# One trunk layer with pooling, bidirectional RWKV scan and routed experts

A Trainium2 kernel in raw Bass, and a series of changes to it. Each change is traced through the code, then its result is given.

The kernel runs a prompt block and a sample block of 128 tokens each through modulation, pooling, a bidirectional RWKV scan, an output projection and a mixture of 32 experts. The sync engine streams weight chunks into the slots of `ring`, the tensor engine multiplies into eight PSUM banks, and the scalar and vector engines evacuate and combine the results. In the scan each group `g` stands for a direction `d` and a pair of tiles `tp`, and its four blocks `i` are the heads of that pair. The expert part is a run-time loop over `n_items` work items, in which `p2` selects tokens, `pw` weights them and its transpose `pwt` is made through `banks[7]`. All order between engines comes from explicit semaphores, whose counts in that loop grow with the pass number `it`.

## The inputs

The reference program's inputs, by name, type and shape:

~~~text
x_prompt: float32 [1, 128, 1024]
x_sample: float32 [1, 128, 1024]
state_fwd: float32 [1, 1, 8, 64, 64]
state_bwd: float32 [1, 1, 8, 64, 64]
c: float32 [1, 1024]
c_ctx: float32 [1024]
w_mod: float32 [1, 1024, 6144]
b_mod: float32 [1, 6144]
norm_mix_w: float32 [1, 1024]
w_in: float32 [1, 1024, 4480]
b_merge: float32 [1, 2048]
pool_w: float32 [1, 4, 128, 128]
pool_scale: float32 [1, 512]
w_pool_out: float32 [1, 512, 1024]
shift_mu: float32 [1, 1920]
decay_w0: float32 [1, 2, 512]
decay_w2: float32 [1, 2, 64, 512]
iclr_a0: float32 [1, 2, 512]
iclr_a2: float32 [1, 2, 64, 512]
gate_w2: float32 [1, 128, 512]
k_k: float32 [1, 512]
k_a: float32 [1, 512]
r_k: float32 [1, 8, 64]
ln_x_w: float32 [1, 512]
ln_x_b: float32 [1, 512]
w_rwkv_out: float32 [1, 512, 1024]
w_o: float32 [1, 1024, 1024]
norm_ffn_w: float32 [1, 1024]
router_w: float32 [1, 1024, 32]
router_b: float32 [1, 32]
expert_w_gu: float32 [1, 32, 1024, 2048]
expert_b_gu: float32 [1, 32, 2048]
expert_w_down: float32 [1, 32, 1024, 1024]
expert_b_down: float32 [1, 32, 1024]
norm_final_w: float32 [1024]
~~~

## The kernel

This version passes the check below. Parts that the changes do not touch are left out, as marked.

~~~python
import concourse.bass as bass
from concourse import mybir
from contextlib import ExitStack
F32 = mybir.dt.float32
I32 = mybir.dt.int32
U32 = mybir.dt.uint32
ALU = mybir.AluOpType
ACT = mybir.ActivationFunctionType
AX = mybir.AxisListType
P = 128
D = 1024
T = 128
NS = 2
TT = NS * T
KT = D // P
POOLW = 512
RW = 512
NT = RW // P
HS = 64
GRID_W = 64
RCOLS = 3 * RW + 3 * P
RTILES = RCOLS // P
OFF_M = POOLW + RCOLS
WINDOWS = (2, 4, 8, 16)
NE = 32
FF = 1024
SLOTS = 64
EXTRA = 16
ITEMS = NE + EXTRA + 1
DECAY = 0.6065306597126334
LIMIT = 7.0
ALPHA = 1.702
RMS_EPS = 1e-6
GN_EPS = 1e-5 * HS
RING = 12
FRING = 8
CW = 2048
GU_CHUNKS = KT
DN_CHUNKS = 4
def front_chunks():
    out = [("w_mod", 256 * i, 256) for i in range(8)]
    out += [("w_in", POOLW + 256 * i, 256) for i in range(RTILES // 2)] + [("w_in", OFF_M - P, P)]
    out += [("w_in", 0, 256), ("w_in", 256, 256)]
    out += [("w_mod", 2048 + 256 * i, 256) for i in range(16)]
    out += [("w_in", OFF_M + 256 * i, 256) for i in range(8)]
    out += [("w_pool_out", 512 * i, 512) for i in range(2)]
    out += [("w_rwkv_out", 512 * i, 512) for i in range(2)]
    out += [("w_o", 256 * i, 256) for i in range(4)]
    return out
CHUNKS = front_chunks()
NF = len(CHUNKS)
C_MODA, C_RWKV, C_POOL, C_MODB, C_MERGE, C_POUT, C_ROUT, C_WO = 0, 8, 16, 18, 34, 42, 44, 46
# ... lines 53 to 68 left out
FRONT_USES = [len(range(s, NF, FRING)) for s in range(FRING)] + [0] * (RING - FRING)
def trunk_kernel(nc, A, O, scratch):
    ctx = ExitStack()
    sems = {}
    def S(name):
        if name not in sems:
            sems[name] = ctx.enter_context(nc.semaphore(name))
        return sems[name]
    def sb(name, shape, dt=F32):
        return ctx.enter_context(nc.sbuf_tensor(name, shape, dt))
    ring = sb("ring", [P, RING, CW])
    ident = sb("ident", [P, P])
    ones = sb("ones", [P, P])
# ... lines 82 to 144 left out
    W_M, W_X, W_AT, W_XT = 0, 1, 2, 3
    def kqm(g):
        return ring[:, 8 + g, 0:1024].rearrange("p (i k t) -> p i k t", i=4, k=2)
# ... lines 148 to 192 left out
    banks = [ctx.enter_context(nc.psum_tensor(f"bank{i}", [P, 512], F32)) for i in range(8)]
    def ring_in(c):
        _, _, n = CHUNKS[c]
        rt = min(KT, CW // n)
        return ring[:, c % FRING, 0:rt * n].rearrange("p (k n) -> p k n", k=rt)
    def arrived(eng, c):
        eng.wait_ge(S(f"slot{c % FRING}_full"), 16 * (c // FRING + 1))
    rwv = {n: A[n] for n in ("w_in", "w_mod", "w_pool_out", "w_rwkv_out", "w_o")}
    XB = [(0, 1), (2, 3)]
    PB = [banks[0], banks[5], banks[6], banks[7]]
    CB = [4, 0, 6, 7]
    block = ctx.enter_context(nc.Block())
    @block.sync
    def _(sp):
        sp.dma_start(x[:, 0, :], A["x_prompt"][0]).then_inc(S("x_in"), 16)
        sp.dma_start(x[:, 1, :], A["x_sample"][0]).then_inc(S("x_in"), 16)
        def rows(dst, at, ap, n, s):
            sp.dma_start(dst[at:at + n, :], ap).then_inc(S(s), 16)
        def r128(ap):
            return ap.rearrange("(n p) -> n p", p=P)
        rows(rows_a, 0, r128(A["c_ctx"]), 8, "rows_a_in")
        rows(rows_a, 8, r128(A["c"][0]), 8, "rows_a_in")
        rows(rows_a, 16, r128(A["b_mod"][0]), 48, "rows_a_in")
        rows(rows_a, 64, r128(A["norm_mix_w"][0]), 8, "rows_a_in")
        rows(rows_a, 72, r128(A["norm_ffn_w"][0]), 8, "rows_a_in")
        rows(rows_a, 80, r128(A["b_merge"][0]), 16, "rows_a_in")
        def chunk(c):
            name, c0, n = CHUNKS[c]
            if c >= FRING:
                name_, count = released(c - FRING)
                sp.wait_ge(S(name_), count)
            src = rwv[name][0].rearrange("(k p) n -> p k n", p=P)[:, :, c0:c0 + n]
            sp.dma_start(ring_in(c), src).then_inc(S(f"slot{c % FRING}_full"), 16)
        for c in range(2):
            chunk(c)
        rows(rows_b, 0, r128(A["shift_mu"][0]), 15, "rows_b_in")
        rows(rows_b, 15, r128(A["pool_scale"][0]), 4, "rows_b_in")
        for d in range(2):
            rows(rows_b, 19 + 4 * d, r128(A["iclr_a0"][0, d]), 4, "rows_b_in")
        rows(rows_b, 27, r128(A["k_k"][0]), 4, "rows_b_in")
        rows(rows_b, 31, r128(A["k_a"][0]), 4, "rows_b_in")
        rows(rows_b, 35, A["r_k"][0].rearrange("(n a) c -> n (a c)", a=2), 4, "rows_b_in")
        rows(rows_b, 39, r128(A["ln_x_w"][0]), 4, "rows_b_in")
        rows(rows_b, 43, r128(A["ln_x_b"][0]), 4, "rows_b_in")
        rows(rows_b, 47, r128(A["norm_final_w"]), 8, "rows_b_in")
        for c in range(2, 8):
            chunk(c)
        sp.dma_start(w2, A["decay_w2"][0].rearrange("d l c -> (d l) c")).then_inc(S("lora_in"), 16)
        sp.dma_start(a2, A["iclr_a2"][0].rearrange("d l c -> (d l) c")).then_inc(S("lora_in"), 16)
        sp.dma_start(gw2, A["gate_w2"][0]).then_inc(S("lora_in"), 16)
        sp.dma_start(w0row, A["decay_w0"]).then_inc(S("lora_in"), 16)
        sp.dma_start(poolw, A["pool_w"][0].rearrange("g c d -> c g d")).then_inc(S("poolw_in"), 16)
        for d, n in enumerate(("state_fwd", "state_bwd")):
            for q in range(NT):
                sp.dma_start(s0raw[:, d, q, :].rearrange("v (h k) -> v h k", h=2),
                             A[n][0, 0, 2 * q:2 * q + 2].rearrange("h v k -> v h k")).then_inc(S("state_in"), 16)
        sp.dma_start(rtw[:], A["router_w"][0].rearrange("(k p) e -> p k e", p=P)).then_inc(S("router_in"), 16)
        sp.dma_start(rtb[:], A["router_b"]).then_inc(S("router_in"), 16)
        for c in range(8, NF):
            chunk(c)
        def expert_chunks(e, uses):
            for j in range(RING):
                uses(j)
                if j < GU_CHUNKS:
                    src, dst = A["expert_w_gu"][0][bass.ds(e, 1), j * P:(j + 1) * P, :], ring[:, j, :]
                    src = src.rearrange("o p n -> (o p) n")
                else:
                    r = 2 * P * (j - GU_CHUNKS)
                    src = A["expert_w_down"][0][bass.ds(e, 1), r:r + 2 * P, :].rearrange("o (i p) n -> p (o i) n", i=2)
                    dst = ring[:, j, :].rearrange("p (i n) -> p i n", i=2)
                sp.dma_start(dst, src).then_inc(S(f"slot{j}_full"), 16)
        def first(j):
            if j < FRING:
                name, count = released(max(c for c in range(NF) if c % FRING == j))
                sp.wait_ge(S(name), count)
            elif j == FRING:
                sp.wait_ge(S("y_mm"), 4)
        expert_chunks(0, first)
        sp.wait_ge(S("items_ready"), 1)
        n_items = sp.value_load(item[0:1, ITEMS:ITEMS + 1], min_val=NE, max_val=NE + EXTRA)
        with sp.Fori(1, n_items) as it:
            e = sp.value_load(item[0:1, bass.ds(it, 1)], min_val=0, max_val=NE - 1)
            for_j = lambda j: sp.wait_ge(S("chunk_used"), it * RING + (j + 1 - RING))
            expert_chunks(e, for_j)
        sp.wait_ge(S("stored"), 96)
    @block.gpsimd
    def _(pool):
        g = nc.gpsimd
        n = [0]
        def step(ins):
            n[0] += 1
            ins.then_inc(S("pool_step"), 1)
            pool.wait_ge(S("pool_step"), n[0])
        def signal(ins, name, count):
            ins.then_inc(S(name), 1)
            pool.wait_ge(S(name), count)
        def keep(dst, src, pattern, op, fill, b=0, cm=1):
            step(g.affine_select(out=dst, in_=src, compare_op=op, fill=fill, base=b, pattern=pattern,
                                 channel_multiplier=cm))
        step(g.memset(ident[:], 0.0))
        step(g.memset(ones[:], 1.0))
        keep(ident[:], ident[:], [[-1, P]], ALU.not_equal, 1.0)
        step(g.memset(epsr[:], RMS_EPS))
        step(g.memset(epsg[:], GN_EPS))
        signal(g.memset(rowlo[:], 0.0), "ident_ready", 1)
        keep(low, ones[:], [[-1, P]], ALU.is_gt, 0.0)
        keep(upp[:], ones[:], [[1, P]], ALU.is_gt, 0.0, cm=-1)
        keep(mqr[:, 0, 0, :], ones[:], [[1, P]], ALU.is_gt, 0.0, cm=-1)
        keep(mqr[:, 0, 1, :], ones[:], [[1, P]], ALU.is_ge, 0.0, cm=-1)
        keep(mqr[:, 1, 0, :], ones[:], [[-1, P]], ALU.is_gt, 0.0)
        keep(mqr[:, 1, 1, :], ones[:], [[-1, P]], ALU.is_ge, 0.0)
        step(g.memset(rowlo[0:HS, :], 1.0))
        step(g.memset(bones, 0.0))
        step(g.memset(bmean[:], 0.0))
        for h in range(2):
            step(g.memset(bones[h * HS:(h + 1) * HS, h * HS:(h + 1) * HS], 1.0))
            step(g.memset(bmean[h * HS:(h + 1) * HS, h * HS:(h + 1) * HS], 1.0 / HS))
        for i, w in enumerate(WINDOWS):
            keep(pband[:, i, :], ones[:], [[-1, P]], ALU.is_ge, 0.0, b=w // 2)
            keep(pband[:, i, :], pband[:, i, :], [[1, P]], ALU.is_gt, 0.0, b=w // 2, cm=-1)
        signal(g.memset(base[:], 0.0), "masks_ready", 1)
        for i in range(1, 7):
            m = 2 ** i
            if i >= 3:
                pool.wait_ge(S("bd_used"), i - 1)
            b = bdm[:, i % 2, :]
            bv = b.rearrange("p (n m) -> p n m", m=m)
            keep(bv, ones[:].rearrange("p (n m) -> p n m", m=m), [[-m, P // m], [0, m]], ALU.is_ge, 0.0)
            signal(g.affine_select(out=bv, in_=bv, compare_op=ALU.is_gt, fill=0.0, base=m,
                                   pattern=[[m, P // m], [0, m]], channel_multiplier=-1), "bd_ready", i)
        step(g.iota(iotai[:], [[0, 2], [1, SLOTS]], base=0, channel_multiplier=0))
        step(g.tensor_copy(iota2[:], iotai[:]))
        step(g.iota(iotai[:], [[0, P]], base=0, channel_multiplier=1))
        step(g.tensor_copy(eidx[:], iotai[:]))
        step(g.tensor_copy(iota3[:], iota2[:, 0:3]))
        step(g.iota(item[:, 0:NE], [[1, NE]], base=0, channel_multiplier=0))
        step(g.memset(item[:, NE:ITEMS + 1], 0))
        signal(g.tensor_scalar(thr3[:], iota2[:, 0:3], float(SLOTS), float(SLOTS), ALU.mult, ALU.add), "lists_ready", 1)
        pool.wait_ge(S("grow_ready"), 1)
        pool.dma_start(scratch.rearrange("g s (k p) -> (g s k) p", p=P), grow[:]).then_inc(S("gates_out"), 16)
        pool.wait_ge(S("gates_out"), 16)
        pool.wait_ge(S("y_mm"), 4)
        for gi in range(2):
            if gi:
# ... lines 337 to 344 left out
    def _(pe):
# ... lines 346 to 356 left out
        def mod_chunks(c0, bank, n_ct, done):
            for i in range(n_ct // 2):
                arrived(pe, c0 + i)
                w = ring_in(c0 + i)
                for h in range(2):
                    ct = 2 * i + h
                    for k in range(KT):
                        last = mm(bank[:, 2 * ct:2 * ct + 2], w[:, k, h * P:(h + 1) * P], cvec[:, :, k],
                                  start=(k == 0), stop=(k == KT - 1))
                last.then_inc(S(done), 1)
# ... lines 367 to 417 left out
        MB = [banks[1], banks[4]]
# ... lines 419 to 462 left out
                if 2 * j + d >= 2:
                    pe.wait_ge(S("bk_ready"), 2 * j + d - 1)
                b = banks[2 + d]
                for q in range(NT):
                    last = tr(b[:, q * P:(q + 1) * P], bfin[:, d, q, :], ident[:])
                last.then_inc(S("bk_done"), 1)
        for s in range(NS):
            pe.wait_ge(S("scan_ops_ready"), s + 1)
            pe.wait_ge(S("grow_ready"), 1)
            for g in range(4):
                d, tp = g // 2, g % 2
                if g >= 2:
                    pe.wait_ge(S("a_evac"), 4 * s + g - 1)
                elif s == 1:
                    pe.wait_ge(S("y_evac"), 2)
                    pe.wait_ge(S("state_copied"), 1)
                elif g == 0:
                    pe.wait_ge(S("bk_ready"), 4)
                ba, bat = banks[2 * (g % 2)], banks[2 * (g % 2) + 1]
                for i in range(4):
                    h, q = i // 2, 2 * tp + i % 2
                    r = slice(h * HS, (h + 1) * HS)
                    b, c = (ba, bat)[h], (i % 2) * T
                    mm(b[:, c:c + T], qr[r, d, s, q, 0, :], bt[r, d, s, q, :], start=True, stop=True)
                    last = mm(b[:, 2 * T + c:3 * T + c], bt[r, d, s, q, :], qr[r, d, s, q, 0, :], start=True, stop=True)
                last.then_inc(S("a_mm"), 1)
            for l in range(1, 7):
                for g in range(4):
                    n = 24 * s + 4 * (l - 1) + g
                    if l == 1:
                        pe.wait_ge(S("a_evac"), 4 * s + g + 1)
                    else:
                        pe.wait_ge(S("x_upd"), n - 4 + 1)
                    if n >= 2:
                        pe.wait_ge(S("m_evac"), n - 1)
                    b = banks[4 + g % 2]
                    for i in range(4):
                        last = mm(b[:, i * T:(i + 1) * T], work[:, g, W_AT, i, :], work[:, g, W_X, i, :], start=True, stop=True)
                    last.then_inc(S("m_mm"), 1)
                for g in range(4):
                    n = 24 * s + 4 * (l - 1) + g
                    pe.wait_ge(S("m_evac"), n + 1)
                    if g >= 2:
                        pe.wait_ge(S("x_upd"), n - 2 + 1)
                    bx, bxt = XB[g % 2]
                    for i in range(4):
                        if l < 6:
                            mm(banks[bx][:, i * T:(i + 1) * T], work[:, g, W_XT, i, :], work[:, g, W_M, i, :], start=True, stop=True)
                        last = mm(banks[bxt][:, i * T:(i + 1) * T], work[:, g, W_M, i, :], work[:, g, W_XT, i, :], start=True, stop=True)
                    last.then_inc(S("x_mm"), 1)
            for tp in range(2):
                for d in range(2):
                    g = 2 * d + tp
                    n = 4 * s + 2 * tp + d
                    pe.wait_ge(S("x_upd"), 24 * s + 20 + g + 1)
                    if tp == 0 and d == 0:
                        pe.wait_ge(S("x_upd"), 24 * s + 24)
                    if n % 4:
                        pe.wait_ge(S("kq_evac"), n)
                    for i in range(4):
                        h, q = i // 2, 2 * tp + i % 2
                        r = slice(h * HS, (h + 1) * HS)
                        mm(banks[i // 2][:, (i % 2) * 256:(i % 2 + 1) * 256], kt_[r, d, s, q, :],
                           qr[r, d, s, q, :, :].rearrange("p k t -> p (k t)"), start=True, stop=True)
                        last = mm(banks[(2, 6)[h]][:, (i % 2) * T:(i % 2 + 1) * T], bt[r, d, s, q, :], qr[r, d, s, q, 1, :], start=True, stop=True)
                    last.then_inc(S("kq_mm"), 1)
                    pe.wait_ge(S("kq_evac"), n + 1)
                    for i in range(4):
                        h, q = i // 2, 2 * tp + i % 2
                        r = slice(h * HS, (h + 1) * HS)
                        o = banks[(3, 7)[h]][:, (i % 2) * HS:(i % 2 + 1) * HS]
                        last = mm(o, kqm(g)[:, i, 0, :], vt[:, s, q * P + h * HS:q * P + (h + 1) * HS],
                                  start=True, stop=(s == 0))
                        if s == 1:
                            last = mm(o, qr[r, d, s, q, 0, :], s0t[r, d * NT + q, :], start=False, stop=True)
                    last.then_inc(S("z_mm"), 1)
                    pe.wait_ge(S("z_evac"), n + 1)
                    if n:
                        pe.wait_ge(S("u_evac"), n)
                    for i in range(4):
                        last = mm(banks[4][:, i * HS:(i + 1) * HS], work[:, g, W_XT, i, :], zs[:, d, i, :], start=True, stop=True)
                    last.then_inc(S("u_mm"), 1)
                pe.wait_ge(S("u_evac"), 4 * s + 2 * tp + 2)
                if s or tp:
                    pe.wait_ge(S("y_evac"), 2 * s + tp)
                for qi in range(2):
                    q = 2 * tp + qi
                    for h in range(2):
                        i = 2 * h + qi
                        r = slice(h * HS, (h + 1) * HS)
                        o = banks[5][r, qi * T:(qi + 1) * T]
                        for d in range(2):
                            g = 2 * d + tp
                            mm(o, vt[:, s, q * P + h * HS:q * P + (h + 1) * HS], kqm(g)[:, i, 1, :], start=(d == 0), stop=False)
                            last = mm(o, us[:, g, i, :], work[:, g, W_AT, i, :], start=False, stop=(d == 1 and s == 0))
                        if s == 1:
                            for d in range(2):
                                last = mm(o, s0t[r, d * NT + q, :], qr[r, d, s, q, 1, :], start=False, stop=(d == 1))
                last.then_inc(S("y_mm"), 1)
            if s == 0:
                for d in range(2):
                    for q in range(NT):
                        g, qi = 2 * d + q // 2, q % 2
                        for h in range(2):
                            i = 2 * h + qi
                            r = slice(h * HS, (h + 1) * HS)
                            o = banks[6][r, (d * NT + q) * HS:(d * NT + q + 1) * HS]
                            mm(o, us[:, g, i, :], bkt[:, 0, d, q * P + h * HS:q * P + (h + 1) * HS], start=True, stop=False)
                            last = mm(o, vt[:, s, q * P + h * HS:q * P + (h + 1) * HS], bkt[:, 1, d, q * P + h * HS:q * P + (h + 1) * HS],
                                      start=False, stop=True)
                last.then_inc(S("state_mm"), 1)
        for m in range(16):
            c = C_MERGE + m // 2
            arrived(pe, c)
            if m >= 4:
                pe.wait_ge(S("merge_ready"), m - 3)
            for k in range(KT):
                last = mm(banks[m % 4][:, 0:TT], ring_in(c)[:, k, (m % 2) * P:(m % 2 + 1) * P], hnT[:, k, :],
                          start=(k == 0), stop=(k == KT - 1))
            last.then_inc(S("merge_mm"), 1)
            if m == 7:
                pe.wait_ge(S("y_evac"), 4)
                pe.wait_ge(S("state_copied"), 1)
                for q in range(NT):
                    last = mm(banks[(4, 6)[q // 2]][:, (q % 2) * TT:(q % 2 + 1) * TT], bmean[:], kk[:, q, :], start=True, stop=True)
                last.then_inc(S("mean_mm"), 1)
        pe.wait_ge(S("ysq_ready"), 1)
        for q in range(NT):
            last = mm(banks[(4, 6)[q // 2]][:, (q % 2) * TT:(q % 2 + 1) * TT], bmean[:], raw[:, q, :], start=True, stop=True)
        last.then_inc(S("var_mm"), 1)
        def branch(c0, src, bb, used, done):
            for m in range(KT):
                c = c0 + m // 4
                arrived(pe, c)
                if m >= 2:
                    pe.wait_ge(S(used), m - 1)
                for k in range(4):
                    last = mm(banks[bb + m % 2][:, 0:TT], ring_in(c)[:, k, (m % 4) * P:(m % 4 + 1) * P], src[:, k, :],
                              start=(k == 0), stop=(k == 3))
                last.then_inc(S(done), 1)
        pe.wait_ge(S("merge_ready"), 16)
        branch(C_POUT, pmT, 0, "pout_used", "pout_mm")
        pe.wait_ge(S("yn_ready"), 1)
        branch(C_ROUT, kk, 2, "rout_used", "rout_mm")
        pe.wait_ge(S("rout_used"), KT)
        for c in range(4):
            arrived(pe, C_WO + c)
            for s in range(NS):
                n = 2 * c + s
                if n >= 4:
                    pe.wait_ge(S("wo_used"), n - 3)
                for k in range(KT):
                    last = mm(banks[(0, 1, 5, 4)[n % 4]][:, 0:256], ms[:, k, s * T:(s + 1) * T], ring_in(C_WO + c)[:, k, :],
                              start=(k == 0), stop=(k == KT - 1))
                last.then_inc(S("wo_mm"), 1)
        for s in range(NS):
            pe.wait_ge(S("xn2_ready"), s + 1)
            for k in range(KT):
                last = tr(banks[k // 2][:, (k % 2) * TT + s * T:(k % 2) * TT + (s + 1) * T], xn2[:, s, k * P:(k + 1) * P], ident[:])
        last.then_inc(S("xn2T_done"), 1)
        pe.wait_ge(S("hn2_ready"), 2)
        pe.wait_ge(S("router_in"), 32)
        for s in range(NS):
            for k in range(KT):
                mm(banks[5][:, s * NE:(s + 1) * NE], hnT[:, k, s * T:(s + 1) * T], rtw[:, k, :], start=(k == 0), stop=False)
# ... lines 628 to 649 left out
        def gather():
            for k in range(KT):
                for s in range(NS):
                    last = mm(banks[6][:, k * SLOTS:(k + 1) * SLOTS], x2t[:, s, k * P:(k + 1) * P], p2[:, s, 0:SLOTS],
                              start=(s == 0), stop=(s == NS - 1))
            last.then_inc(S("gathered"), 1)
# ... lines 656 to 666 left out
        with pe.Fori(0, n_items) as it:
            G, L = banks[4], banks[5]
# ... lines 669 to 674 left out
            for j in range(GU_CHUNKS):
                pe.wait_ge(S(f"slot{j}_full"), it * 16 + 16 * (FRONT_USES[j] + 1))
                for b, o in ((G, 0), (L, FF)):
                    for h in range(2):
                        last = mm(b[h * SLOTS:(h + 1) * SLOTS, :], xg[:, j, :], ring[:, j, o + h * 512:o + (h + 1) * 512],
                                  start=False, stop=(j == GU_CHUNKS - 1))
                last.then_inc(S("chunk_used"), 1)
            pe.wait_ge(S("sel_ready"), it + 2)
            gather()
            pe.wait_ge(S("pw_ready"), it + 1)
            for s in range(NS):
                last = tr(banks[7][:, s * T:(s + 1) * T], pw[:, s, :], ident[:])
            last.then_inc(S("pwt_done"), 1)
            pe.wait_ge(S("act_ready"), it + 1)
            for j in range(4):
# ... lines 690 to 692 left out
            for j in range(DN_CHUNKS):
                pe.wait_ge(S(f"slot{GU_CHUNKS + j}_full"), it * 16 + 16 * (FRONT_USES[GU_CHUNKS + j] + 1))
                for i in range(2):
                    c = 2 * j + i
                    for h in range(2):
                        last = mm(G[h * SLOTS:(h + 1) * SLOTS, :], actT[:, c % 4, c // 4, :],
                                  ring[:, GU_CHUNKS + j, i * D + h * 512:i * D + (h + 1) * 512],
                                  start=(c == 0), stop=(c == 7))
                last.then_inc(S("chunk_used"), 1)
            pe.wait_ge(S("pwt_ready"), it + 1)
            pe.wait_ge(S("ysb_ready"), it + 1)
# ... lines 704 to 709 left out
    def _(act):
# ... lines 711 to 760 left out
        for n in range(8):
            s, tp, d = n // 4, (n // 2) % 2, n % 2
            g = 2 * d + tp
            act.wait_ge(S("z_mm"), n + 1)
            for h in range(2):
# ... lines 766 to 807 left out
        def gathered_out(n):
            act.wait_ge(S("gathered"), n)
            af(xg.rearrange("p k s -> p (k s)"), banks[6][:, :], ACT.Copy).then_inc(S("xg_ready"), 1)
        gathered_out(1)
        with act.Fori(0, n_items) as it:
            act.wait_ge(S("g_ready"), it + 1)
            af(sgb, gsb, ACT.Sigmoid, scale=ALPHA).then_inc(S("sg_ready"), 1)
            gathered_out(it + 2)
            act.wait_ge(S("pwt_done"), it + 1)
            af(pwt.rearrange("p s t -> p (s t)"), banks[7][:, 0:TT], ACT.Copy).then_inc(S("pwt_ready"), 1)
            act.wait_ge(S("chunk_used"), it * RING + RING)
            af(ysb, banks[4][:, :], ACT.Copy).then_inc(S("ysb_ready"), 1)
        act.wait_ge(S("res_ready"), 1)
# ... lines 821 to 828 left out
    def _(dve):
        v = nc.vector
        MUL, ADD, SUB = ALU.mult, ALU.add, ALU.subtract
        n = [0]
        def step(ins):
            n[0] += 1
            ins.then_inc(S("dve_step"), 1)
        def sync():
            dve.wait_ge(S("dve_step"), n[0])
        def own(ins):
            step(ins)
            sync()
        def last_of(name, count):
            dve.wait_ge(S(name), count)
        def bc(ap, m):
            return ap.unsqueeze(1).to_broadcast([P, m, ap.shape[-1]])
        def col(ap, m):
            return ap.unsqueeze(2).to_broadcast([P, ap.shape[-1], m])
# ... lines 847 to 900 left out
            def add(dst, src, j):
                return v.scalar_tensor_tensor(dst, src, mu[:, j, ct:ct + 1], dst, MUL, ADD)
# ... lines 903 to 991 left out
        def b4(i):
            return banks[i][:].rearrange("p (i t) -> p i t", i=4)
        for s in range(NS):
# ... lines 995 to 1007 left out
            for l in range(1, 7):
# ... lines 1009 to 1017 left out
                last_of("x_upd", 24 * s + 4 * l)
            for tp in range(2):
                for d in range(2):
                    g = 2 * d + tp
                    dve.wait_ge(S("kq_mm"), 4 * s + 2 * tp + d + 1)
                    for j in range(2):
                        step(v.tensor_tensor(kqm(g)[:, 2 * j:2 * j + 2, :, :].rearrange("p i k t -> p i (k t)"),
# ... lines 1025 to 1028 left out
                    last.then_inc(S("kq_evac"), 1)
                dve.wait_ge(S("y_mm"), 2 * s + tp + 1)
                v.tensor_tensor(kk[:, 2 * tp:2 * tp + 2, s * T:(s + 1) * T], banks[5][:, 0:2 * T].rearrange("p (q t) -> p q t", q=2),
                                corr[:, 2 * tp:2 * tp + 2, s * T:(s + 1) * T], ADD).then_inc(S("y_evac"), 1)
        last_of("y_evac", 4)
        dve.wait_ge(S("mean_mm"), 1)
        def pair(ap, j):
            return ap[:, 2 * j:2 * j + 2, :].rearrange("p c t -> p (c t)")
# ... lines 1037 to 1078 left out
        dve.wait_ge(S("logits_mm"), 1)
        own(v.tensor_copy(lg[:].rearrange("p s e -> p (s e)"), banks[5][:, 0:NS * NE]))
        for s in range(NS):
            own(v.max(top8[:, s, :], lg[:, s, :]))
            own(v.max_index(idx8[:, s, :], top8[:, s, :], lg[:, s, :]))
        step(v.tensor_copy(idxf[:], idx8[:]))
        v.tensor_scalar(fstat[:, 0:2], top8[:, :, 0], -1.0, None, MUL).then_inc(S("top_ready"), 1)
        dve.wait_ge(S("x2_mm"), 1)
        for j in range(2):
            v.tensor_copy(x2t[:, 1, j * 512:(j + 1) * 512], banks[2 + j][:, :]).then_inc(S("x2_ready"), 1)
        dve.wait_ge(S("exp_ready"), 1)
        own(v.reduce_sum(fstat[:, 2:4], tw[:], axis=AX.X))
        own(v.reciprocal(fstat[:, 2:4], fstat[:, 2:4]))
        for s in range(NS):
            own(v.tensor_scalar(twn[:, s, :], tw[:, s, :], fstat[:, 2 + s:3 + s], None, MUL))
        dve.wait_ge(S("lists_ready"), 1)
        for s in range(NS):
            for j in range(4):
                d0, d1 = (sel[:, s, :], comb[:, s, :]) if j == 0 else (oh[:], lg[:, s, :])
                step(v.tensor_scalar(d0, iota2[:, 0:NE], idxf[:, s, j:j + 1], None, ALU.is_equal))
                own(v.tensor_scalar(d1, iota2[:, 0:NE], idxf[:, s, j:j + 1], twn[:, s, j:j + 1], ALU.is_equal, MUL))
                if j:
                    step(v.tensor_tensor(sel[:, s, :], sel[:, s, :], oh[:], ADD))
                    own(v.tensor_tensor(comb[:, s, :], comb[:, s, :], lg[:, s, :], ADD))
        v.tensor_copy(oh[:], sel[:, 0, :]).then_inc(S("sel_done"), 1)
        dve.wait_ge(S("rank_mm"), 1)
        own(v.scalar_tensor_tensor(rank[:], banks[6][:, 0:2 * NE].rearrange("p (s e) -> p s e", s=NS), 1.0, sel[:], ADD, MUL))
        step(v.tensor_scalar(rank[:], rank[:], -1.0, None, ADD))
        own(v.tensor_copy(cnt[:, 0:1], banks[6][0:NE, 64:65]))
        own(v.tensor_scalar(fl[:], thr3[0:NE, :], cnt[:, 0:1], None, ALU.is_lt))
        v.reduce_sum(cnt[:, 1:2], fl[:], axis=AX.X).then_inc(S("extra_ready"), 1)
        dve.wait_ge(S("pos_mm"), 1)
        own(v.tensor_copy(cnt[:, 2:3], banks[6][0:NE, 65:66]))
        own(v.tensor_scalar(posc[:], iota3[0:NE, :], cnt[:, 2:3], None, ADD))
        for c in range(3):
            own(v.tensor_scalar(oh16[:, c, :], iota2[0:NE, 0:EXTRA], posc[:, c:c + 1], fl[:, c:c + 1], ALU.is_equal, MUL))
        step(v.tensor_tensor(e16[:, 0, :], oh16[:, 0, :], oh16[:, 1, :], ADD))
        own(v.scalar_tensor_tensor(e16[:, 1, :], oh16[:, 1, :], 2.0, oh16[:, 0, :], MUL, ADD))
        step(v.tensor_tensor(e16[:, 0, :], e16[:, 0, :], oh16[:, 2, :], ADD))
        own(v.scalar_tensor_tensor(e16[:, 1, :], oh16[:, 2, :], 3.0, e16[:, 1, :], MUL, ADD))
        v.tensor_scalar(e16[:, 1, :], e16[:, 1, :], float(SLOTS), None, MUL).then_inc(S("e16_ready"), 1)
        dve.wait_ge(S("list_mm"), 1)
        step(v.tensor_copy(item[0:1, NE:NE + EXTRA], banks[6][0:1, 96:96 + EXTRA]))
        step(v.tensor_copy(base[:, NE:NE + EXTRA], banks[6][:, 128:128 + EXTRA]))
        own(v.tensor_scalar(item[0:1, ITEMS:ITEMS + 1], banks[6][0:1, 66:67], float(NE), None, ADD))
        def choose(n, e):
            for s in range(NS):
                last = v.tensor_scalar(p2[:, s, :], iota2[:], base[:, bass.ds(n, 1)], rank[:, s, bass.ds(e, 1)], ADD, ALU.is_equal)
            last.then_inc(S("sel_ready"), 1)
        def expert_row(e):
            v.tensor_copy(sele, ident[0:NE, bass.ds(e, 1)].to_broadcast([NE, SLOTS])).then_inc(S("sele_ready"), 1)
        v.tensor_copy(oh[:], sel[:, 0, :]).then_inc(S("items_ready"), 1)
        dve.wait_ge(S("items_ready"), 1)
        n_items = dve.value_load(item[0:1, ITEMS:ITEMS + 1], min_val=NE, max_val=NE + EXTRA)
        dve.wait_ge(S("combT_mm"), 1)
        choose(0, 0)
        expert_row(0)
        with dve.Fori(0, n_items) as it:
            e = dve.value_load(item[0:1, bass.ds(it, 1)], min_val=0, max_val=NE - 1)
            nxt = dve.value_load(item[0:1, bass.ds(it + 1, 1)], min_val=0, max_val=NE - 1)
            dve.wait_ge(S("pwt_done"), it)
            dve.wait_ge(S("sel_ready"), it + 1)
            for s in range(NS):
                last = v.tensor_scalar(pw[:, s, :], p2[:, s, :], comb[:, s, bass.ds(e, 1)], None, MUL)
            last.then_inc(S("pw_ready"), 1)
            dve.wait_ge(S("pw_ready"), it + 1)
            dve.wait_ge(S("gathered"), it + 1)
            choose(it + 1, nxt)
            dve.wait_ge(S("chunk_used"), it * RING + GU_CHUNKS)
            v.tensor_scalar(gsb, banks[4][:, :], LIMIT, None, ALU.min).then_inc(S("g_ready"), 1)
            v.tensor_scalar(lcb, banks[5][:, :], LIMIT, -LIMIT, ALU.min, ALU.max).then_inc(S("lin_done"), 1)
            expert_row(nxt)
            dve.wait_ge(S("lin_done"), it + 1)
            v.scalar_tensor_tensor(lcb, lcb, 1.0, gsb, ADD, MUL).then_inc(S("gl_done"), 1)
            dve.wait_ge(S("gl_done"), it + 1)
            dve.wait_ge(S("sg_ready"), it + 1)
            v.tensor_tensor(act_, lcb, sgb, MUL).then_inc(S("act_ready"), 1)
            dve.wait_ge(S("actT_done"), it + 1)
            v.tensor_copy(actT.rearrange("p j h s -> p (j h s)"), banks[5][:, :]).then_inc(S("actT_ready"), 1)
        dve.wait_ge(S("scattered"), n_items)
        dve.wait_ge(S("gbc_in"), 64)
        dve.wait_ge(S("wfin_in"), 16)
        for s in range(NS):
            for h in range(2):
                cs = slice(512 * h, 512 * h + 512)
                step(v.tensor_tensor(gbc[:, s, cs], gbc[:, s, cs], banks[2 * s + h][:, :], MUL))
        sync()
        v.tensor_tensor(x[:], x[:], gbc, ADD).then_inc(S("res_ready"), 1)
        last_of("res_ready", 1)
        dve.wait_ge(S("rms3_ready"), 1)
        own(v.reciprocal(fstat[:, 2:4], fstat[:, 2:4]))
        for s in range(NS):
            v.scalar_tensor_tensor(x[:, s, :], x[:, s, :], fstat[:, 2 + s:3 + s], wbuf, MUL, MUL).then_inc(S("out_ready"), 1)
    return ctx
_INS = ['x_prompt', 'x_sample', 'state_fwd', 'state_bwd', 'c', 'c_ctx', 'w_mod', 'b_mod', 'norm_mix_w', 'w_in', 'b_merge',
        'pool_w', 'pool_scale', 'w_pool_out', 'shift_mu', 'decay_w0', 'decay_w2', 'iclr_a0', 'iclr_a2', 'gate_w2',
        'k_k', 'k_a', 'r_k', 'ln_x_w', 'ln_x_b', 'w_rwkv_out', 'w_o', 'norm_ffn_w', 'router_w', 'router_b',
        'expert_w_gu', 'expert_b_gu', 'expert_w_down', 'expert_b_down', 'norm_final_w']
_OUTS = [(1, 128, 1024), (1, 128, 1024), (1, 1, 8, 64, 64), (1, 1, 8, 64, 64)]
def kernel(**inputs):
    import numpy as np
    import concourse.bacc as bacc
    from concourse.bass_utils import run_bass_kernel_spmd
    nc = bacc.Bacc("TRN2", target_bir_lowering=False, num_devices=1)
    arrays, A = {}, {}
    for name in _INS:
        a = np.ascontiguousarray(inputs[name])
        arrays[f"in_{name}"] = a
        A[name] = nc.dram_tensor(f"in_{name}", a.shape, mybir.dt.from_np(a.dtype), kind="ExternalInput").ap()
    outs = [nc.dram_tensor(f"out_{i}", s, F32, kind="ExternalOutput").ap() for i, s in enumerate(_OUTS)]
    scratch = nc.dram_tensor("gate_rows", (2, NS, D), F32, kind="Internal").ap()
    ctx = trunk_kernel(nc, A, outs, scratch)
    ctx.close()
    r = run_bass_kernel_spmd(nc, [arrays], core_ids=[0])
    return tuple(r.results[0][f"out_{i}"] for i in range(4))
~~~

## The check

Each version is built for the chip and then run in the instruction-level simulator with its race detector on. The run must end, and the outputs must be finite and agree with the reference within bounds. A version can fail by a data race (a PSUM bank conflict among them), a semaphore race, a deadlock, NaN or inf, wrong values, a read of memory that it has not written, or a refusal by the build. The simulator fills memory that was never written with NaN and refuses most reads of bytes that still belong to an earlier tile.

## Change 1, to the kernel above

~~~diff
--- before.py
+++ after.py
@@ -1136,7 +1136,6 @@
         with dve.Fori(0, n_items) as it:
             e = dve.value_load(item[0:1, bass.ds(it, 1)], min_val=0, max_val=NE - 1)
             nxt = dve.value_load(item[0:1, bass.ds(it + 1, 1)], min_val=0, max_val=NE - 1)
-            dve.wait_ge(S("pwt_done"), it)
             dve.wait_ge(S("sel_ready"), it + 1)
             for s in range(NS):
                 last = v.tensor_scalar(pw[:, s, :], p2[:, s, :], comb[:, s, bass.ds(e, 1)], None, MUL)
~~~

The change removes the vector engine's wait on `pwt_done` at the top of its item loop, ahead of the multiplies that write `pw`. Two things are to be checked: whether the transposes that read `pw` for the previous item are ordered before those writes by the waits that remain, and whether `p2` holds the current item's selection when those multiplies read it.

The tensor engine reads `pw` in `last = tr(banks[7][:, s * T:(s + 1) * T], pw[:, s, :], ident[:])` and only then meets `pe.wait_ge(S("act_ready"), it + 1)`. The vector engine signals `act_ready` with the multiply that writes `act_`. Its next line, `dve.wait_ge(S("actT_done"), it + 1)`, is all that stands between that multiply and the copy of `banks[5]` into `actT`. The count therefore reports tensor work on this pass's `act_`, queued behind the `pw` transposes. The Trainium skill's page "TensorE: Matmul & The Clock Gate" says matmuls complete in program order, and a transpose is a matmul. The reads of `pw` are over before the vector engine leaves the pass. In pass 0 the deleted wait asked for a count of 0.

`choose(0, 0)` brings `sel_ready` to 1, and `choose(it + 1, nxt)` brings it to `it + 2`. The remaining `dve.wait_ge(S("sel_ready"), it + 1)` thus holds the multiplies until item `it`'s selection has landed. The next rewrite of `p2` stands behind `pw_ready` and `gathered`, both at `it + 1`, so both readers have finished.

Verdict: it passes the check.

Result: the version passed the check.

## Change 2, to the kernel above

~~~diff
--- before.py
+++ after.py
@@ -548,7 +548,7 @@
                 for qi in range(2):
                     q = 2 * tp + qi
                     for h in range(2):
-                        i = 2 * h + qi
+                        i = 2 * qi + h
                         r = slice(h * HS, (h + 1) * HS)
                         o = banks[5][r, qi * T:(qi + 1) * T]
                         for d in range(2):
@@ -564,7 +564,7 @@
                     for q in range(NT):
                         g, qi = 2 * d + q // 2, q % 2
                         for h in range(2):
-                            i = 2 * h + qi
+                            i = 2 * qi + h
                             r = slice(h * HS, (h + 1) * HS)
                             o = banks[6][r, (d * NT + q) * HS:(d * NT + q + 1) * HS]
                             mm(o, us[:, g, i, :], bkt[:, 0, d, q * P + h * HS:q * P + (h + 1) * HS], start=True, stop=False)
~~~

The change computes `i` as `2 * qi + h` in place of `2 * h + qi` in both the `y_mm` and the `state_mm` matmuls. Two things are to be checked: whether `kqm(g)`, `us` and `work` are filled in the block order by which these readers index them, and whether each `vt` slice meets the block of its own head `h` and tile `q`.

The `kq_mm` and `z_mm` loops both use `h, q = i // 2, 2 * tp + i % 2`. The latter reads `kqm(g)[:, i, 0, :]` beside the `vt` slice of that `q` and `h`, so `kqm(g)` is stored in the order `2 * h + qi`. The `a_mm` loop numbers its blocks by the same rule, the doubling loops carry `i` through `work`, and `u_mm` carries it into `banks[4]`. Blocks 0 to 3 are (`qi`, `h`) = (0,0), (1,0), (0,1), (1,1).

The readers now compute `2 * qi + h`. For (0,1) that is block 1, filled for (1,0); for (1,0) it is block 2, filled for (0,1). In `y_mm` the `vt` slice of head `4 * tp + 1` meets `kqm(g)` of head `4 * tp + 2`, a product that belongs to no head. The `us` and `work` blocks match each other, yet their term lands in the other head's rows and columns of `banks[5]`.

Heads 1, 2, 5 and 6 are wrong for both `s`, and the evacuation writes them, with `corr` added, into `kk`, which feeds the `C_ROUT` projection. In `state_mm` the same four heads contract a foreign `us` with their own `bkt`, so the final states are wrong too.

Verdict: it gives wrong values.

Result: the version gave wrong values.

~~~text
output 0 (1, 128, 1024): relative error 2.694e-01 (under 2e-2 is asked for); farthest at (0, 57, 763): -0.2105308622121811 for -3.5411925315856934
output 1 (1, 128, 1024): relative error 2.421e-01 (under 2e-2 is asked for); farthest at (0, 96, 982): -0.579805314540863 for -3.7312629222869873
output 2 (1, 1, 8, 64, 64): relative error 2.976e-01 (under 2e-2 is asked for); farthest at (0, 0, 5, 9, 62): -3.9957797527313232 for -1.9653626680374146
output 3 (1, 1, 8, 64, 64): relative error 2.530e-01 (under 2e-2 is asked for); farthest at (0, 0, 2, 31, 43): 4.847870826721191 for 2.5631103515625
~~~

## Change 3, to the kernel above

This one passes the check and is taken as given; later changes start from it.

~~~diff
--- before.py
+++ after.py
@@ -272,8 +272,9 @@
         n_items = sp.value_load(item[0:1, ITEMS:ITEMS + 1], min_val=NE, max_val=NE + EXTRA)
         with sp.Fori(1, n_items) as it:
             e = sp.value_load(item[0:1, bass.ds(it, 1)], min_val=0, max_val=NE - 1)
-            for_j = lambda j: sp.wait_ge(S("chunk_used"), it * RING + (j + 1 - RING))
-            expert_chunks(e, for_j)
+            def again(j):
+                sp.wait_ge(S("chunk_used"), it * RING + (j + 1 - RING))
+            expert_chunks(e, again)
         sp.wait_ge(S("stored"), 96)
     @block.gpsimd
     def _(pool):
~~~

## Change 4, on top of change 3

~~~diff
--- before.py
+++ after.py
@@ -1137,7 +1137,6 @@
         with dve.Fori(0, n_items) as it:
             e = dve.value_load(item[0:1, bass.ds(it, 1)], min_val=0, max_val=NE - 1)
             nxt = dve.value_load(item[0:1, bass.ds(it + 1, 1)], min_val=0, max_val=NE - 1)
-            dve.wait_ge(S("pwt_done"), it)
             dve.wait_ge(S("sel_ready"), it + 1)
             for s in range(NS):
                 last = v.tensor_scalar(pw[:, s, :], p2[:, s, :], comb[:, s, bass.ds(e, 1)], None, MUL)
~~~

The change deletes the wait for `pwt_done` to reach `it` that opens each pass of the vector engine's item loop. Two things are to be checked: whether the vector engine's wait on `actT_done` in the preceding pass implies that the tensor engine has finished transposing `pw`, and whether the remaining uses of `pwt_done` still order the reads and writes of `banks[7]` and `pwt`.

Within one pass the tensor engine issues the two transposes of `pw` with the increment of `pwt_done`, then `pe.wait_ge(S("act_ready"), it + 1)`, then its work on `act_`. Count `it + 1` of `act_ready` comes from the vector engine's `v.tensor_tensor(act_, lcb, sgb, MUL)`, and the vector engine next waits for `actT_done` at `it + 1` before copying `banks[5]` into `actT`. What `actT_done` reports is thus behind the `pw` transposes in the tensor queue. Matmuls complete in program order, as the Trainium skill's page "TensorE: Matmul & The Clock Gate" states, so `pw` has been read before the next pass rewrites it.

The scalar engine keeps `act.wait_ge(S("pwt_done"), it + 1)` ahead of its copy from `banks[7]` to `pwt`. The tensor engine waits for `pwt_ready` at `it + 1` late in the same pass, so that copy is over before the transposes of pass `it + 1` write `banks[7]`. The scalar engine rewrites `pwt` only after `pwt_done` reaches `it + 2`, an increment queued behind all tensor work of pass `it`. In its loop the vector engine touches neither buffer, so both orders stand without its wait.

Verdict: it passes the check.

Result: the version passed the check.
